# A change to a kernel

A Trainium2 kernel in raw Bass. Each change is traced through the code before it is run; then its result is given, and at the end why.

## The inputs

From the reference program:

~~~python
D_MODEL = 2048
BATCH = 1
SEQ = 256
DEPTH = 1
MEM_LEN = 256
A_HEADS = 6
A_HEAD_DIM = 128
A_KV_RANK = 256
IDX_HEADS = 16
IDX_DIM = 64
TOPK_MAX = 256
Q_BLOCK = 128
B_HEADS = 12
B_KV_HEADS = 2
B_HEAD_DIM = 64
WINDOW = 128
BAND_BLOCK = 128
C_HEADS = 4
C_HEAD_DIM = 128
NUM_BUCKETS = 32
MAX_DISTANCE = 128
EPS = 1e-6
A_WIDTH = A_HEADS * A_HEAD_DIM
B_WIDTH = B_HEADS * B_HEAD_DIM
B_KV_WIDTH = B_KV_HEADS * B_HEAD_DIM
C_WIDTH = C_HEADS * C_HEAD_DIM
N_BRANCH = 3
IN_SIZES = (A_WIDTH, A_KV_RANK, IDX_HEADS * IDX_DIM, IDX_DIM, IDX_HEADS, A_WIDTH,
            B_WIDTH, B_KV_WIDTH, B_KV_WIDTH, B_WIDTH,
            C_WIDTH, C_WIDTH,
            N_BRANCH * D_MODEL)
IN_COLS = sum(IN_SIZES)
N_META = 16
POOL_WIDTH = D_MODEL // 2
POOL_WINDOWS = (2, 4, 8, 16)
N_POOL_GROUPS = len(POOL_WINDOWS)
POOL_GROUP_DIM = POOL_WIDTH // N_POOL_GROUPS
CONV_WIDTH = D_MODEL // 2
CONV_KERNEL = 31
D_FF = 4 * D_MODEL
IN_COLS_2 = POOL_WIDTH + 2 * CONV_WIDTH + 2 * D_MODEL
def setup_inputs(seed=0):
    out = dict(first_inputs(seed))
    for name, value in second_inputs(seed + 1).items():
        if name != "x":
            out[name + "_2"] = value
    return out
def setup_inputs(seed=0):
    import zlib
    import numpy as np
    out = dict(_drawn_inputs(seed))
    spreads = {}
    factors = {'norm_g': 2.907,
     'kv_norm_g': 8.0,
     'idx_k_ln_g': 4.277,
     'idx_k_ln_b': 7.786,
     'q_norm_a': 8.0,
     'k_norm_a': 8.0,
     'q_norm_b': 8.0,
     'k_norm_b': 8.0,
     'sinks_b': 200.0,
     'mem_norm_g': 8.0,
     'q_norm_c': 8.0,
     'k_norm_c': 8.0,
     'gate_bias': 8.0,
     'b_dw_2': 200.0,
     'conv_ln_b_2': 200.0,
     'meta_2': 6.211,
     'g_pre_mix_2': 8.0,
     'pool_scale_2': 8.0,
     'conv_ln_g_2': 64.0,
     'g_post_mix_2': 8.0,
     'g_pre_mlp_2': 8.0,
     'g_post_mlp_2': 8.0}
    for name, (base, spread) in spreads.items():
        noise = np.random.default_rng([zlib.crc32(name.encode()), seed]).standard_normal(out[name].shape)
        drawn = base * np.exp(spread * noise) if base else spread * noise
        out[name] = __import__('jax').numpy.asarray(drawn.astype(out[name].dtype))
    for name, factor in factors.items():
        out[name] = (out[name] * factor).astype(out[name].dtype)
    return out
~~~

## The kernel

This version passes the check below. Parts that the changes do not touch are left out, as marked.

~~~python
import math
from contextlib import ExitStack
import numpy as np
import concourse.bass as bass
from concourse import mybir
F32 = mybir.dt.float32
F32R = mybir.dt.float32r
ALU = mybir.AluOpType
ACT = mybir.ActivationFunctionType
AX = mybir.AxisListType.X
P = 128
D = 2048
KT = D // P
T = 256
META = 16
TM = T + META
A_HEADS, B_HEADS, C_HEADS = 6, 12, 4
IDX_HEADS, IDX_DIM, B_DIM = 16, 64, 64
# ... lines 19 to 30 left out
ROW = 512
SLAB = 4
STAGES = 8
COPIES = 16
PAIRS = 4
# ... lines 36 to 75 left out
def repeat(eng, count, unroll, body, chain=None, links=0):
# ... lines 77 to 92 left out
    def __init__(self, w, col0, slabs, rhs, ready=None, width=None, cols=GROUP, stride=GROUP, row0=0, rows=None, fine=False):
        self.w, self.col0, self.slabs, self.rhs, self.width, self.cols, self.stride, self.row0 = w, col0, slabs, rhs, width, cols, stride, row0
        self.ready, self.rows, self.by_rows, self.fine = ready, rows, cols == ROW, fine
class Job:
    def __init__(self, steps, parts, unroll, by_tile=0, in_turns=False):
        self.steps, self.parts, self.unroll, self.by_tile = steps, parts, unroll, by_tile
# ... lines 99 to 102 left out
        self.S = len(self.pieces)
# ... lines 104 to 113 left out
def build(nc, A, out):
    ctx = ExitStack()
    with ctx:
# ... lines 117 to 125 left out
        stage_rows = at("stage_rows", 0, [P, STAGES, 2, ROW])
        high_rows = at("high_rows", 32, [P, PAIRS, 2, ROW], F32R)
        low_rows = at("low_rows", 48, [P, PAIRS, 2, ROW], F32R)
        params = at("params", 64, [P, PARAMS])
        ident = at("ident", 66, [P, P])
# ... lines 131 to 138 left out
        Z = 85
        hT = at("hT", Z, [P, KT, 2, T], F32R)
        late = at("late", Z + 32, [P, 26, T])
        mem_pair = at("mem_pair", Z + 32, [P, KT, 2, T], F32R)
        bkv = at("bkv", Z + 58, [P, 2, 2 * P])
        mem_in = at("mem_in", Z + 64, [P, 2, D])
# ... lines 145 to 204 left out
        aux = ctx.enter_context(nc.psum_tensor("aux", [P, 4, 512], F32))
# ... lines 206 to 222 left out
        landed = [sem(f"landed{s}") for s in range(STAGES)]
        issued, high_done, split_done, used, acc_free = sem("issued"), sem("high_done"), sem("split_done"), sem("used"), sem("acc_free")
        act_link, dve_link, pool_link = sem("act_link"), sem("dve_link"), sem("pool_link")
        S = {}
        def s(name):
            if name not in S:
                S[name] = sem(name)
            return S[name]
        starts = bucket_starts()
        A = {n: (v[0] if v.shape[0] == 1 else v) for n, v in A.items()}
        def column(name, k=0):
            return params[:, COL[name] + k:COL[name] + k + 1]
        RS = {"x": 0, "mem": 2, "ik": 4, "ck": 6, "aq": 14, "ckv": 26, "ak": 28, "cq": 40, "bq": 48, "bk": 72}
# ... lines 236 to 244 left out
        INDEX_AT = {"early": {21: 0, 22: 2, 25: 4, 26: 6, 29: 8, 30: 10}, "late": {0: 12, 1: 14}}
        TOPK_AT = {n: r for r, n in enumerate((3, 5, 6, 8, 9, 11, 12, 14))}
        HEADS = [("A", h) for h in range(A_HEADS)] + [("C", h) for h in range(C_HEADS)] + [("B", h) for h in range(B_HEADS)]
# ... lines 248 to 254 stand in the diff
        META_AT = 4
        UP_B, HEADS_END = 11, 44
        MERGED_AT = {"w_up_b": {UP_B * r + 12: r for r in range(3)}, "w_o": {1: 3}}
        RESIDUAL_AT = {"w_o": {8 * r + 9: r for r in range(3)}, "glu_in": {0: 3}}
        SQUARES_AT = {8: 0, 16: 1, 24: 2, 31: 3}
# ... lines 260 to 269 stand in the diff
            return table.get(n - lag)
        def head_cols(kind, t):
            if kind == "C":
                return t * T, (t + 1) * T
# ... lines 274 to 296 left out
        class Tokens:
            def __init__(self, pair, first):
                self.pair, self.first = pair, first
            def __getitem__(self, at):
                _, k, half, cols = at
                return self.pair[:, k, half, self.first + cols.start:self.first + cols.stop]
        def by_rows(w, col0, slabs, lhs, ready=None):
# ... lines 304 to 315 left out
        for w, b, slabs, before in (("w_up_a", 0, 3, 0), ("w_up_c", 2, 2, 3), ("w_up_b", 1, 3, 5)):
# ... lines 317 to 339 left out
        for name, job in order:
# ... lines 341 to 344 left out
        def load_slab(sp, job, i, u, idx):
            step = i * job.unroll + u
            n, n_static = job.slab(i, u, idx)
            p, _, k, kt, _ = job.pieces[idx]
            slot = n_static % STAGES
            sp.wait_ge(split_done, n + 1)
            sp.sem_inc(issued, 1)
            rows = slice((p.row0 + k) * P, (p.row0 + k + kt) * P)
            src = p.w[rows, bass.ds(p.col0 + step * p.stride, p.cols)] if p.stride else p.w[POOL_ORDER[step], :, :]
            sp.dma_start((stage_rows if p.by_rows else stage)[:, slot, 0:kt, 0:p.cols], src.rearrange("(k p) n -> p k n", p=P)).then_inc(landed[slot], 16)
        def round_high(act, job, i, u, idx):
# ... lines 356 to 358 left out
            act.wait_ge(landed[slot], 16 * (n_static // STAGES + 1) + i * (16 * (job.unroll * job.S // STAGES)))
            act.wait_ge(used, n + 1)
            src, high = (stage_rows, high_rows) if p.by_rows else (stage, w_high)
            act.activation(high[:, pr, 0:kt, 0:p.cols], src[:, slot, 0:kt, 0:p.cols], ACT.Copy).then_inc(high_done, 1)
        def subtract_low(dve, job, i, u, idx):
# ... lines 364 to 366 left out
            dve.wait_ge(high_done, n + 1)
            src, high, low = (stage_rows, high_rows, low_rows) if p.by_rows else (stage, w_high, w_low)
            dve.tensor_tensor(low[:, pr, 0:kt, 0:p.cols], src[:, slot, 0:kt, 0:p.cols],
                              high[:, pr, 0:kt, 0:p.cols].bitcast(F32), ALU.subtract).then_inc(split_done, 1)
        def stream(eng, split, name, body=None, chain=None, links=0, beside=None, lead=None, hold=0, at_once=False):
            job = jobs[name]
            tail = -(-PAIRS // job.S)
            def step(i, u, known):
                for idx, (_, part, _, _, last) in enumerate(job.pieces):
                    ahead = u * job.S + idx + PAIRS
# ... lines 377 to 383 left out
                    elif known:
                        n = job.slab0 + i * job.unroll * job.S + ahead
                        if n < len(stream_of_slabs):
                            j2, s2, idx2 = stream_of_slabs[n]
                            split(eng, j2, s2 // j2.unroll, s2 % j2.unroll, idx2)
                    else:
                        split(eng, job, i, ahead // job.S, ahead % job.S)
                    if last and body and not at_once:
                        body(i, u, part)
                    if beside:
                        beside((i * job.unroll + u) * job.S + idx)
            count = job.steps - tail
            looped = 0 if beside or count // job.unroll < 2 else count // job.unroll * job.unroll
            if looped:
                repeat(eng, looped, job.unroll, lambda i, u: step(i, u, False), chain, links * job.unroll)
            for n in range(looped, job.steps):
                step(n // job.unroll, n % job.unroll, True)
        def by_tile(pe, job, i, u):
            pieces = list(enumerate(job.pieces))[-job.by_tile:]
            for t in range(2):
                for idx, (p, part, k0, kt, _) in pieces:
                    n, n_static = job.slab(i, u, idx)
                    pr = n_static % PAIRS
                    _, bank, _ = job.group(i, u, part)
                    if t == 0:
                        if p.ready:
                            name, before = p.ready
                            pe.wait_ge(s(name), before + (k0 + kt + 1) // 2)
                        pe.wait_ge(split_done, STAGES + n + 1)
                    bk = acc[:, 2 * bank + t, 0:p.cols]
                    for k in range(kt):
                        final = k0 + k == sum(p.slabs) - 1
                        high, low = high_rows[:, pr, k, 0:p.cols], low_rows[:, pr, k, 0:p.cols]
                        x_high, x_low = (p.rows[:, k0 + k, half, t * P:(t + 1) * P] for half in range(2))
                        pe.matmul(bk, x_high, high, start=False, stop=False)
                        pe.matmul(bk, x_high, low, start=False, stop=False)
                        mm = pe.matmul(bk, x_low, high, start=False, stop=final)
                    if t == 1:
# ... lines 422 to 428 stand in the diff
                        by_tile(pe, job, i, u)
                    continue
                n, n_static = job.slab(i, u, idx)
                g, bank, _ = job.group(i, u, part)
                if k0 == 0:
# ... lines 434 to 444 stand in the diff
                        bk = acc[:, 2 * bank + t, 0:p.cols]
                        x_high, x_low = (p.rows[:, k0 + k, half, t * P:(t + 1) * P] for half in range(2))
                        pe.matmul(bk, x_high, high, start=first, stop=False)
                        pe.matmul(bk, x_high, low, start=False, stop=False)
                        mm = pe.matmul(bk, x_low, high, start=False, stop=final)
                for ks, j in [(range(a, min(a + (2 if halved else kt), kt)), j) for a in range(0, kt, 2 if halved else kt)
                              for j in range(0 if p.rows else p.cols // P)]:
                    bk = acc[:, 2 * bank + j, :]
                    if halved and j == 0:
                        name, before = p.ready
# ... lines 455 to 457 left out
                    if p.width:
                        for k in ks:
                            first, final = k0 + k == 0, last and k == kt - 1
                            a, b = p.rhs(k0 + k if p.stride else 2 * POOL_ORDER[u] + k)
                            dst = bk[:, 0:p.width]
                            pe.matmul(dst, tile(w_high, k), b, start=first, stop=False)
                            pe.matmul(dst, tile(w_low, k), a, start=False, stop=False)
                            mm = pe.matmul(dst, tile(w_high, k), a, start=False, stop=final)
# ... lines 466 to 471 left out
                    for k in ks[1 if opened else 0:]:
                        mm = pe.matmul(bk, tile(w_high, k), p.rhs(k0 + k)[0], start=False, stop=last and k == kt - 1, skip_group_check=True)
                mm.then_inc(used, 1)
                if beside:
                    beside((i * job.unroll + u) * job.S + idx)
        def group_done(eng, job, i, u, part=0):
# ... lines 478 to 486 left out
        def _(sp):
# ... lines 488 to 490 left out
            def load_rows(group, members, name_of_sem):
                at_row = 0
                for name, n in members:
                    sp.dma_start(prow[at_row:at_row + n, group, :], rows(name)).then_inc(s(name_of_sem), 16)
                    at_row += n
                return at_row
            def other_params():
                at_row = load_rows(1, ROWS1, "params_in")
                for name in HALF_ROWS:
                    for half in range(2):
                        sp.dma_start(prow[at_row:at_row + 1, 1, half * 64:half * 64 + 64], A[name].rearrange("(a n) -> a n", a=1)).then_inc(s("params_in"), 16)
                    at_row += 1
                taps = A["w_dw_2"].rearrange("t (c n) -> (t c) n", n=P)
                for half in range(2):
                    sp.dma_start(prow[0:DW_ROWS // 2, 2 + half, :], taps[half * DW_ROWS // 2:(half + 1) * DW_ROWS // 2, :]).then_inc(s("params_in"), 16)
                sp.dma_start(relb[:], A["rel_bias"]).then_inc(s("params_in"), 16)
                sp.dma_start(sinks, A["sinks_b"].partition_broadcast(P)).then_inc(s("sinks_in"), 16)
            x_of_rows = A["x"][0] if A["x"].shape[0] == 1 else A["x"]
            for name in names:
                job = jobs[name]
# ... lines 511 to 517 stand in the diff
                            for c in X_AFTER[n]:
                                cols = slice(c * 512, (c + 1) * 512)
                                sp.dma_start(x_in[:, :, cols], xr[:, cols].rearrange("(t p) d -> p t d", p=P)).then_inc(s("x_in"), 16)
                        if n == 9:
                            other_params()
                    continue
                repeat(sp, job.steps, job.unroll, lambda i, u: [load_slab(sp, job, i, u, idx) for idx in range(job.S)])
            for e in range(8):
                t, r = e // 4, e % 4
                sp.wait_ge(s("rows_ready"), e + 1)
                sp.dma_start(out[0, t * P:(t + 1) * P, r * ROW:(r + 1) * ROW], y_rows[:, t, r * ROW:(r + 1) * ROW]).then_inc(s("stored"), 16)
            sp.wait_ge(s("stored"), 16 * 8)
        @block.gpsimd
        def _(pool):
            link = Chain(pool, pool_link)
            link(pool.memset(ones[:], 1.0))
            pool.sem_inc(s("ones_made"), 1)
            link(pool.memset(ident[:], 0.0))
            link(pool.affine_select(out=ident[:], in_=ident[:], compare_op=ALU.not_equal, fill=1.0, base=0,
                                    pattern=[[-1, P]], channel_multiplier=1))
            pool.sem_inc(s("ident_made"), 1)
# ... lines 539 to 542 left out
            pool.sem_inc(s("consts"), 1)
# ... lines 544 to 550 left out
            for r in range(P // COPIES):
                first = r * COPIES
                pool.wait_ge(used, PAIRS + jobs["early"].slab0 + READ_AT + 2 * r)
                pool.dma_start(toep[first:first + COPIES, :, :],
                               bass.AP(bias_dram, P - 1 - first, [[3 * P - 1, COPIES], [3 * P * COPIES, NB], [1, T]])).then_inc(s("toep_in"), 16)
# ... lines 556 to 604 left out
            for q, g in enumerate(POOL_ORDER):
# ... lines 606 to 615 left out
                pool.sem_inc(s("windowed"), 1)
# ... lines 617 to 620 left out
            for e in range(6):
                r, t = e // 2, e % 2
                v = y_rows[:, t, r * ROW:(r + 1) * ROW]
                pool.wait_ge(s("row_squared"), e + 1)
                pool.tensor_tensor(v, v, gain_rows[:, r * ROW:(r + 1) * ROW], ALU.mult).then_inc(s("y_scaled"), 1)
        @block.scalar
        def _(act):
            def rounding(name, body=None, beside=None, at_once=False):
# ... lines 629 to 635 stand in the diff
                act.activation(r, r, ACT.Sqrt).then_inc(s("chain_root"), 1)
            def chain_root(c):
                a, b = CHAINS[c]
# ... lines 639 to 645 stand in the diff
            def row_squares(src, kind, t, done):
# ... lines 647 to 657 stand in the diff
                act.wait_ge(s("chain_done"), 2)
                act.wait_ge(acc_free, 2 + group)
                for t in range(2):
                    act.activation(dst[:, t, :], banks[:, t, :], ACT.Copy, scale=rs_col("mem", t)).then_inc(s("mem_rows"), 1)
# ... lines 662 to 668 stand in the diff
                    if n == 5:
                        act.wait_ge(s("x_in"), 64)
                    else:
                        act.wait_ge(s("input_squared"), 1)
                    row_squares(x_in, "x", n - 5, "input_squared")
                if n == 7:
                    chain_root(0)
                if n in (8, 9):
# ... lines 677 to 683 stand in the diff
                    act.wait_ge(s("params_copied"), 5)
                if 10 <= n < 14:
                    for q in (2 * (n - 10), 2 * (n - 10) + 1):
# ... lines 687 to 693 left out
            stream(act, round_high, "mem_kv", beside=beside_mem, lead=lead_mem)
# ... lines 695 to 725 left out
            def index_steps(name, n):
                first = stages(INDEX_AT[name], n, 0)
# ... lines 728 to 732 left out
            def head_steps(name, n):
                unit = stages(TURN_AT[name], n, 0)
                if unit is not None:
# ... lines 736 to 745 left out
                    act.activation(dst, turned_banks[:, 0:w], ACT.Copy).then_inc(s("probs_copied"), len(unit))
# ... lines 747 to 762 left out
            def turned_keys(dst, bank, gain, turned, count, done):
                act.wait_ge(s(turned), count)
                act.activation(dst, aux[:, bank, :].rearrange("p (a t) -> p a t", a=2), ACT.Copy, scale=gain).then_inc(s(done), 1)
            def beside_early(n):
# ... lines 767 to 777 left out
                if n == 17:
                    for a in range(2):
                        act.activation(ckv_pair[:, a, 0, :], early[:, E_CKV + a, :], ACT.Copy, scale=column("kv_norm_g", a)).then_inc(s("ckv_high"), 1)
# ... lines 781 to 783 left out
            def kv_body(i, u, part):
# ... lines 785 to 790 left out
                for t in range(2):
                    act.activation(kv_rows[:, t, r * ROW:(r + 1) * ROW], banks[:, t, :], ACT.Copy, scale=rs_col("ckv", t)).then_inc(s("kv_rows"), 1)
# ... lines 793 to 864 left out
            def high_scaled(pair, q, bank, first_col, gain, turned_sem, done):
                act.wait_ge(s(turned_sem), q + 1)
                for a in range(2):
                    k = 2 * q + a
                    act.activation(pair[:, k, 0, first_col:first_col + T], aux[:, bank, a * T:(a + 1) * T], ACT.Copy,
                                   scale=column(gain, k)).then_inc(s(done), 1)
# ... lines 871 to 888 left out
                head_steps("w_up_c", n)
            gate_groups("w_up_a", 0, 3, lambda n: head_steps("w_up_a", n))
            gate_groups("w_up_c", 4, 5, beside_up_c)
# ... lines 892 to 933 left out
            def layer_norm_steps(n):
# ... lines 935 to 944 left out
                if q is not None:
                    act.wait_ge(s("conv_scaled"), q + 1)
                    for k in (2 * q, 2 * q + 1):
                        act.activation(square[:, q % 2, (k % 2) * T:(k % 2 + 1) * T], conv[:, k, :], ACT.Sigmoid,
                                       bias=column("conv_ln_b_2", k), scale=column("conv_ln_g_2", k)).then_inc(s("conv_sig"), 1)
                        act.wait_ge(s("conv_sig"), k + 1)
                        act.activation(conv[:, k, :], conv[:, k, :], ACT.Identity,
                                       bias=column("conv_ln_b_2", k), scale=column("conv_ln_g_2", k)).then_inc(s("conv_affine"), 1)
            def conv_high(q):
# ... lines 954 to 956 left out
                act.activation(conv_pair[:, 2 * q:2 * q + 2, 0, :], conv[:, 2 * q:2 * q + 2, :], ACT.Copy).then_inc(s("conv_high"), 1)
            def sigmoid_rows(dst, banks, done, count):
                for t in range(2):
                    act.activation(dst[t], banks[:, t, :], ACT.Sigmoid, scale=rs_1[:, t:t + 1]).then_inc(s(done), 1)
                act.wait_ge(s(done), count)
                act.sem_inc(acc_free, 1)
            def gate_b_body(i, u, part):
                r = 4 * i + u
                banks, group = group_done(act, jobs["conv_gates"], i, u, part)
                if part == 1:
                    for a in range(2):
                        k = 2 * POOL_ORDER[r] + a
                        act.activation(y_pair[:, k, 0, :], banks[:, a, 0:T], ACT.Copy, scale=column("pool_scale_2", k)).then_inc(s("y_high"), 1)
# ... lines 970 to 991 left out
            def mixed_squares(banks, r, t):
# ... lines 993 to 995 left out
                act.activation(square[:, t, 0:ROW], banks[:, t, :], ACT.Square, accum_out=sums_2[:, t, r:r + 1]).then_inc(s("mix_squared"), 1)
# ... lines 997 to 1019 left out
            stream(act, round_high, "w_o_2", mixed_body, beside=beside_wo_2, lead=last_mixed)
# ... lines 1021 to 1025 left out
            def square_residual(n):
                if n < 8:
# ... lines 1028 to 1030 left out
                    act.activation(square[:, t, 0:ROW], h_rows[:, t, r * ROW:(r + 1) * ROW], ACT.Square,
                                   accum_out=sums_3[:, t, r:r + 1]).then_inc(s("h2_squared"), 1)
            def last_down(i, u, part):
                r = 2 * i + u
                for t in range(2):
# ... lines 1036 to 1039 left out
                    act.activation(square[:, e % 2, 0:ROW], y_rows[:, t, r * ROW:(r + 1) * ROW], ACT.Square,
                                   accum_out=row_sums[:, t, r:r + 1]).then_inc(s("row_squared"), 1)
                    if r == 3:
                        act.wait_ge(s("chain_var"), 11 + t)
                        act.activation(out_rs[:, t:t + 1], out_rs[:, t:t + 1], ACT.Sqrt).then_inc(s("chain_root"), 1)
            for q in range(4):
                rounding(f"w_up{q}", beside=square_residual if q == 0 else None)
# ... lines 1047 to 1057 stand in the diff
                for _ in range(count):
                    pe.transpose(aux[:, bank, P:2 * P], ident[:], ident[:])
            pe.sem_inc(used, PAIRS)
            pe.wait_ge(s("ident_made"), 1)
            keep_running(5, 2)
            pe.wait_ge(s("consts"), 1)
            pe.wait_ge(s("params0_in"), 16 * len(ROWS0))
            pe.transpose(aux[:, 3, 0:N0], prow[0:N0, 0, :], ident[0:N0, 0:N0]).then_inc(s("params_turned"), 1)
            def turn_unit(src, q, first):
                if q >= 4:
                    pe.wait_ge(s("pair_ready"), first + q - 3)
                for a in range(2):
                    k = 2 * q + a
# ... lines 1071 to 1084 stand in the diff
                if n == 9:
                    pe.wait_ge(s("pair_ready"), 8)
                    pe.wait_ge(s("params_in"), 16 * (len(ROWS1) + 2 * len(HALF_ROWS) + 3))
                    for q, (c0, w) in enumerate(PARAM_GROUPS[1:]):
                        pe.transpose(aux[:, 3, q * P:q * P + w], prow[0:w, 1 + q, :], ident[0:w, 0:w])
                    pe.transpose(aux[0:NB, 3, 3 * P:3 * P + BUCKETS], relb[:], ident[0:BUCKETS, 0:BUCKETS]).then_inc(s("params_turned"), 1)
                if 10 <= n < 14:
                    if n == 10:
                        pe.wait_ge(s("x_scaled"), 2)
                    for q in (2 * (n - 10), 2 * (n - 10) + 1):
# ... lines 1095 to 1101 stand in the diff
                    head_sums(i)
            def head_sums(i):
                kind, r = SQUARED[i]
# ... lines 1105 to 1110 left out
                for t in range(2):
                    for a in range(1 if kind == "ik" else 2):
                        v = square[:, i % 2, a * T + t * P:a * T + (t + 1) * P]
                        if kind == "ik":
                            mm = pe.matmul(aux[:, 1, base + t:base + t + 1], v[0:IDX_DIM, :], ones[0:IDX_DIM, 0:1], start=True, stop=True)
                        elif kind == "ckv":
                            mm = pe.matmul(aux[:, 1, base + t:base + t + 1], v, ones[:, 0:1], start=(a == 0), stop=(a == 1))
                        elif kind == "bq":
                            c = base + t * B_HEADS + 2 * (2 * r + a)
                            mm = pe.matmul(aux[:, 1, c:c + 2], v, halves[:], start=True, stop=True)
                        else:
                            c = base + t * (A_HEADS if kind == "aq" else C_HEADS) + 2 * r + a
                            mm = pe.matmul(aux[:, 1, c:c + 1], v, ones[:, 0:1], start=True, stop=True)
                mm.then_inc(s("summed"), 1)
            def turn_keys(rows, bank, p, done):
                for a in range(2):
                    h = 2 * p + a
                    for t in range(2):
                        mm = pe.transpose(aux[:, bank, (2 * a + t) * P:(2 * a + t + 1) * P], rows[:, t, h * P:(h + 1) * P], ident[:])
                mm.then_inc(s(done), 1)
            def index_steps(name, n):
                first = stages(INDEX_AT[name], n, 0)
                for h in () if first is None else (first, first + 1):
# ... lines 1134 to 1141 left out
            def beside_early(n):
                if n == 1:
# ... lines 1144 to 1146 left out
                    for t in range(2):
                        mm = pe.transpose(aux[:, 2, t * P:(t + 1) * P], ikw[:, t * P:(t + 1) * P], ident[:])
                    mm.then_inc(s("iw_turned"), 1)
                sum_steps("early", n)
                if n == 6:
                    pe.wait_ge(s("ik_diag"), 2)
                    for t in range(2):
                        mm = pe.matmul(aux[:, 1, t * P:(t + 1) * P], ones[:], k_diag[:, t, :], start=True, stop=True)
                    mm.then_inc(s("ik_spread"), 1)
# ... lines 1156 to 1163 left out
            def unit_logits(unit):
# ... lines 1165 to 1171 left out
                for h in unit:
# ... lines 1173 to 1184 left out
                    for t in range(2):
                        lo, hi = head_cols(kind, t)
                        mm = pe.matmul(aux[:, logits_bank(h), lo:hi], q[:, t * P:(t + 1) * P], k[:, 0:hi - lo], start=True, stop=True)
                    mm.then_inc(s("qk"), 1)
            def turn_probs(unit):
# ... lines 1190 to 1195 left out
                for h in unit:
                    l, w = logits_of(h)
                    for c in range(w // P):
                        mm = pe.transpose(turned_banks[:, at:at + P], l[:, c * P:(c + 1) * P], ident[:])
                        at += P
                mm.then_inc(s("probs_turned"), len(unit))
            def weigh_values(unit):
# ... lines 1203 to 1205 left out
                for h in unit:
# ... lines 1207 to 1217 left out
                    if kind == "C":
                        for t in range(2):
                            for st in range(2):
                                at = (2 * t + st) * P
                                mm = pe.matmul(dst[:, t * P:(t + 1) * P], v[:, st, lo:hi], p[:, at:at + P], start=(st == 0), stop=(st == 1))
                    else:
                        pe.matmul(dst[:, 0:P], v[:, 0, lo:hi], p[:, 0:P], start=True, stop=True)
                        pe.matmul(dst[:, P:T], v[:, 0, lo:hi], p[:, P:2 * P], start=True, stop=False)
                        mm = pe.matmul(dst[:, P:T], v[:, 1, lo:hi], p[:, 2 * P:3 * P], start=False, stop=True)
# ... lines 1227 to 1232 left out
            def beside_late(name):
                def steps(n):
# ... lines 1235 to 1245 left out
                    if n == 55:
                        pe.wait_ge(s("bk_scaled"), 1)
                        for t in range(2):
                            mm = pe.transpose(aux[:, 1, t * P:(t + 1) * P], bkv[:, t, 0:P], ident[:])
# ... lines 1250 to 1257 left out
            products("w_up_c", lambda n: head_steps("w_up_c", n))
            def turn_rows(rows, q, bank, done):
                for a in range(2):
                    k = 2 * q + a
                    for t in range(2):
                        mm = pe.transpose(aux[:, bank, (2 * a + t) * P:(2 * a + t + 1) * P], rows[:, t, k * P:(k + 1) * P], ident[:])
# ... lines 1264 to 1275 left out
            def residual_turn(name, n):
# ... lines 1277 to 1280 left out
                for q in (2 * r, 2 * r + 1):
                    if q >= 2:
                        pe.wait_ge(s("pair_ready"), 16 + q - 1)
                    turn_rows(h_rows, q, 2 + q % 2, "h1_turned")
            def beside_wo(n):
                merged_turn("w_o", n)
                if n == META_AT:
                    pe.wait_ge(s("meta_in"), 16)
                    pe.wait_ge(s("merged_ready"), 8)
                    for k in range(KT):
                        mm = pe.transpose(aux[:, 0, k * META:(k + 1) * META], meta_in[:, k * P:(k + 1) * P], ident[0:META, 0:META])
                    mm.then_inc(s("meta_turned"), 1)
                residual_turn("w_o", n)
            def beside_values(n):
                residual_turn("glu_in", n)
                if n == 2:
                    pe.wait_ge(s("diag"), 3)
                    pe.matmul(aux[:, 1, 0:META], ones[0:META, :], meta_diag[:], start=True, stop=True)
                    for t in range(2):
                        mm = pe.matmul(aux[:, 1, META + t * P:META + (t + 1) * P], ones[:], diag[:, t, :], start=True, stop=True)
                    mm.then_inc(s("rstd_spread"), 1)
# ... lines 1302 to 1326 left out
            def turn_tile(q, t):
                for a in range(2):
                    k = 2 * q + a
                    mm = pe.transpose(aux[:, q % 4, (2 * a + t) * P:(2 * a + t + 1) * P], h_rows[:, t, k * P:(k + 1) * P], ident[:])
                return mm
            def turn_h2(r):
                pe.wait_ge(s("h2_rows"), 2 * r + 2)
                for q in (2 * r, 2 * r + 1):
                    pe.wait_ge(s("pair_ready"), 24 + q - 3)
# ... lines 1336 to 1348 left out
        def _(dve):
            link = Chain(dve, dve_link)
            dve.sem_inc(split_done, STAGES)
            dve.sem_inc(acc_free, 2)
            dve.wait_ge(s("params_turned"), 1)
            dve.tensor_copy(params[:, 0:N0], aux[:, 3, 0:N0]).then_inc(s("params_copied"), 1)
            dve.wait_ge(s("params_copied"), 1)
            def other_params():
                dve.wait_ge(s("params_turned"), 2)
                for q, (c0, n) in enumerate(PARAM_GROUPS[1:]):
                    dve.tensor_copy(params[:, c0:c0 + n], aux[:, 3, q * P:q * P + n]).then_inc(s("params_copied"), 1)
                dve.tensor_copy(relT[:], aux[0:NB, 3, 3 * P:3 * P + BUCKETS]).then_inc(s("params_copied"), 1)
                dve.wait_ge(s("params_copied"), 5)
            def bias_rows(eighth):
                dve.wait_ge(s("consts"), 1)
                for b in range(eighth * BUCKETS // 8, (eighth + 1) * BUCKETS // 8):
                    lo = T - starts[b + 1]
                    hi = T - starts[b]
                    mm = dve.tensor_scalar(brow[:, lo:hi], zrow[:, lo:hi], relT[:, b:b + 1], None, ALU.add)
                if eighth < 7:
                    return
                mm.then_inc(s("bias_rows"), 1)
# ... lines 1371 to 1374 left out
            def chain_var(c, *parts):
                for kind, first, src, inv_d, eps in parts:
                    n = src.shape[-1]
                    link.put(dve.tensor_scalar(rs[:, RS[kind] + first:RS[kind] + first + n], src, inv_d, eps, ALU.mult, ALU.add))
                dve.wait_ge(dve_link, link.n)
                dve.sem_inc(s("chain_var"), 1)
            def chain_inverse(c):
# ... lines 1382 to 1384 left out
                dve.sem_inc(s("chain_done"), 1)
            def own(kind, n):
                return sq[:, RS[kind]:RS[kind] + n]
# ... lines 1388 to 1403 stand in the diff
            def fold_into(name, dst, tile0=0, done=None):
                job = jobs[name]
                def body(i, u, part):
                    banks, group = group_done(dve, job, i, u)
                    g = i * job.unroll + u
                    dve.wait_ge(acc_free, 2 + group)
# ... lines 1410 to 1416 stand in the diff
                    dve.wait_ge(s("input_squared"), 2)
                    chain_var(0, ("x", 0, own("x", 2), 1.0 / D, EPS))
                    chain_inverse(0)
                    for t in range(2):
                        dve.tensor_scalar(x_in[:, t, :], x_in[:, t, :], rs_col("x", t), None, ALU.mult).then_inc(s("x_scaled"), 1)
                if n == 9:
                    other_params()
                    for i, (a, b) in enumerate((("q_norm_a", "k_norm_a"), ("q_norm_c", "k_norm_c"), ("q_norm_b", "k_norm_b"))):
                        link(dve.tensor_tensor(k_gain[:, i:i + 1], column(a), column(b), ALU.mult))
                if n == 12:
                    for half in range(2):
                        dve.tensor_scalar(center[:, half * 64:half * 64 + 64], ident[0:64, 0:64], 1.0 / IDX_DIM, None, ALU.subtract).then_inc(s("center"), 1)
# ... lines 1429 to 1431 left out
                if n == 12:
                    dve.wait_ge(s("input_squared"), 4)
                    chain_var(1, ("mem", 0, own("mem", 2), 1.0 / D, EPS))
                if n == 13:
                    chain_inverse(1)
            stream(dve, subtract_low, "mem_kv", None, link, 0, beside_mem, lead_mem)
# ... lines 1438 to 1445 left out
            def index_steps(name, n):
                first = stages(INDEX_AT[name], n, 0)
                if first == 0:
                    link(dve.memset(score[:], 0.0))
                for h in () if first is None else (first, first + 1):
# ... lines 1451 to 1457 left out
                if first == IDX_HEADS - 2:
                    dve.wait_ge(s("idx_added"), 2 * IDX_HEADS)
                    dve.sem_inc(s("scored"), 1)
# ... lines 1461 to 1473 left out
            def head_logits(h):
# ... lines 1475 to 1477 left out
                products = aux[:, logits_bank(h), :]
# ... lines 1479 to 1507 left out
                dve.sem_inc(s("logits"), 1)
# ... lines 1509 to 1639 left out
                dve.sem_inc(s("pair_ready"), 1)
# ... lines 1641 to 1674 left out
                head_steps("w_up_c", n)
# ... lines 1676 to 2031 left out
~~~

## The check

Each version is built for the chip and then run in the instruction-level simulator with its race detector on. The run must end, and the outputs must be finite and agree with the reference within bounds. A version can fail by a data race, a semaphore race, a deadlock, NaN or inf, wrong values, a read of memory that it has not written, or a refusal by the build. The simulator fills memory that was never written with NaN and refuses most reads of bytes that still belong to an earlier tile.

## Change 1, to the kernel above

~~~diff
--- before.py
+++ after.py
@@ -248,7 +248,7 @@
         UNITS = [(h,) for h in range(A_HEADS + C_HEADS)] + [(h, h + 1) for h in range(A_HEADS + C_HEADS, len(HEADS), 2)]
         PLACES = {"late": (0, [(17 + 4 * i, 21 + 4 * i, 25 + 4 * i) for i in range(6)]),
                   "w_up_a": (6, [(1, 5, 9), (5, 9, 13), (9, 13, 18), (13, 20, 23), (20, 25, 28), (25, 31, 34), (31, 36, 39)]),
-                  "w_up_c": (13, [(3, 10, 13), (10, 14, 17), (14, 20, 23)])}
+                  "w_up_c": (13, [(3, 10, 13), (10, 15, 18), (15, 21, 24)])}
         def unit_table(stage):
             return {name: {at[stage]: UNITS[first + i] for i, at in enumerate(places)} for name, (first, places) in PLACES.items()}
         LOGITS_AT, TURN_AT, VALUES_AT = unit_table(0), unit_table(1), unit_table(2)
@@ -260,10 +260,10 @@
         MIXED_AT = {"conv_out": {4 * r + 5: r for r in range(3)}, "w_o_2": {1: 3}}
         SILU_AT = {48: 0, 50: 1, 53: 2}
         LATE = {"late": 0, "bkv": 24, "late2": 28}
-        MEM_AFTER = {1: [(4, 256, 512)], 2: [(1, 512, 1024)], 3: [(2, 1024, 1536)], 5: [(3, 1536, 2048)]}
+        MEM_AFTER = {0: [(4, 256, 512)], 2: [(1, 512, 1024)], 3: [(2, 1024, 1536)], 5: [(3, 1536, 2048)]}
         X_AFTER = {5: (0,), 6: (1,), 7: (2, 3)}
-        def mem_units(n):
-            return (n + 2,) if n < 6 else ()
+        def mem_units(n, ahead):
+            return (n + ahead,) if n + ahead < 8 else ()
         def rs_col(kind, i=0):
             return rs[:, RS[kind] + i:RS[kind] + i + 1]
         def stages(table, n, lag):
@@ -422,7 +422,7 @@
                         mm.then_inc(used, 1)
                 if t == 0:
                     mm.then_inc(s("tile0_done"), 1)
-        def multiply(pe, job, i, u, beside=None):
+        def multiply(pe, job, i, u, beside=None, first_slab=None):
             for idx, (p, part, k0, kt, last) in enumerate(job.pieces):
                 if job.by_tile and i * job.unroll + u == job.steps - 1 and idx >= job.S - job.by_tile:
                     if idx == job.S - job.by_tile:
@@ -434,11 +434,15 @@
                     pe.wait_ge(acc_free, g + 1)
                 pr = n_static % PAIRS
                 halved = p.fine and (i, u, idx) == (0, 0, 0)
-                if p.ready and not halved:
+                by_k = first_slab if idx == 0 else None
+                if p.ready and not halved and not by_k:
                     name, before = p.ready
                     pe.wait_ge(s(name), before + ((0 if p.stride else 2 * u) + k0 + kt + 1) // 2)
-                pe.wait_ge(split_done, STAGES + n + 1)
+                if not by_k:
+                    pe.wait_ge(split_done, STAGES + n + 1)
                 for k in range(kt if p.rows else 0):
+                    if by_k:
+                        by_k(k)
                     first, final = k0 + k == 0, last and k == kt - 1
                     high, low = (v[:, pr, k, 0:p.cols] for v in ((high_rows, low_rows) if p.by_rows else (w_high, w_low)))
                     for t in range(2):
@@ -511,7 +515,12 @@
                 if name == "mem_kv":
                     xr = x_of_rows
                     for n in range(2 * job.S):
-                        load_slab(sp, job, 0, n // job.S, n % job.S)
+                        if n == 0:
+                            for k in range(2):
+                                sp.dma_start(stage_rows[:, 0, k, :], A["w_mem_kv"][k * P:(k + 1) * P, 0:ROW]).then_inc(s("first_in") if k == 0 else landed[0], 16)
+                            sp.sem_inc(issued, 1)
+                        else:
+                            load_slab(sp, job, 0, n // job.S, n % job.S)
                         for c, lo, hi in MEM_AFTER.get(n, ()):
                             sp.dma_start(mem_in[:, :, lo:hi], A["mem"][:, lo:hi].rearrange("(t p) d -> p t d", p=P)).then_inc(s(f"mem_in{c}"), 16)
                         if n in X_AFTER:
@@ -629,7 +638,8 @@
                 stream(act, round_high, name, body, beside=beside, at_once=at_once)
             head_count = [0]
             act.dma_start(prow[0:N0, 0, :], A["mem_norm_g"].rearrange("(a n) -> a n", n=P)).then_inc(s("params0_in"), 16)
-            act.dma_start(mem_in[:, :, 0:256], A["mem"][:, 0:256].rearrange("(t p) d -> p t d", p=P)).then_inc(s("mem_in0"), 16)
+            act.dma_start(mem_in[:, :, 0:P], A["mem"][:, 0:P].rearrange("(t p) d -> p t d", p=P)).then_inc(s("mem_in0"), 16)
+            act.dma_start(mem_in[:, :, P:2 * P], A["mem"][:, P:2 * P].rearrange("(t p) d -> p t d", p=P)).then_inc(s("mem_in5"), 16)
             def root():
                 r = rstd[:, 0:T]
                 act.wait_ge(s("chain_var"), 8)
@@ -639,7 +649,7 @@
                 act.wait_ge(s("chain_var"), c + 1)
                 act.activation(rs[:, a:b], rs[:, a:b], ACT.Sqrt).then_inc(s("chain_root"), 1)
             def high_unit(pair, gain, q, first):
-                act.wait_ge(s("turned_pe"), first + q + 1)
+                act.wait_ge(s("turned_pe"), first + q + 2)
                 for a in range(2):
                     k = 2 * q + a
                     act.activation(pair[:, k, 0, :], aux[:, q % 4, a * T:(a + 1) * T], ACT.Copy, scale=column(gain, k)).then_inc(s("pair_high"), 1)
@@ -647,11 +657,18 @@
                 act.activation(junk[:], src[:, t, :], ACT.Square, accum_out=sq[:, RS[kind] + t:RS[kind] + t + 1]).then_inc(s(done), 1)
             act.wait_ge(s("ones_made"), 1)
             act.activation(rs[:, 0:1], ones[:, 0:1], ACT.Sqrt)
-            for q in range(4):
+            act.wait_ge(s("first_in"), 16)
+            act.activation(high_rows[:, 0, 0, :], stage_rows[:, 0, 0, :], ACT.Copy).then_inc(s("pair_high"), 1)
+            act.wait_ge(s("params_copied"), 1)
+            act.wait_ge(s("turned_pe"), 1)
+            act.activation(mem_pair[:, 0, 0, :], aux[:, 0, 0:T], ACT.Copy, scale=column("mem_norm_g", 0)).then_inc(s("pair_high"), 1)
+            act.wait_ge(landed[0], 16)
+            act.activation(high_rows[:, 0, 1, :], stage_rows[:, 0, 1, :], ACT.Copy).then_inc(high_done, 1)
+            act.wait_ge(s("turned_pe"), 2)
+            act.activation(mem_pair[:, 1, 0, :], aux[:, 3, 0:T], ACT.Copy, scale=column("mem_norm_g", 1)).then_inc(s("pair_high"), 1)
+            for q in range(1, 4):
                 round_high(act, jobs["mem_kv"], 0, 0, q)
-                if q == 0:
-                    act.wait_ge(s("params_copied"), 1)
-                if q < 2:
+                if q < 3:
                     high_unit(mem_pair, "mem_norm_g", q, 0)
             def mem_evacuate(step, dst):
                 banks, group = group_done(act, jobs["mem_kv"], 0, step)
@@ -662,7 +679,7 @@
                 act.wait_ge(s("mem_rows"), 2 * step + 2)
                 act.sem_inc(acc_free, 1)
             def lead_mem(n):
-                for q in mem_units(n):
+                for q in mem_units(n, 3):
                     high_unit(mem_pair, "mem_norm_g", q, 0)
             def beside_mem(n):
                 if n in (5, 6):
@@ -677,7 +694,7 @@
                     act.wait_ge(s("input_squared"), 2)
                     if n == 9:
                         act.wait_ge(s("input_squared"), 3)
-                    for c in range(5):
+                    for c in range(6):
                         act.wait_ge(s(f"mem_in{c}"), 16)
                     row_squares(mem_in, "mem", n - 8, "input_squared")
                 if n == 10:
@@ -1047,11 +1064,11 @@
                 rounding(f"w_down{q}", last_down if q == 3 else None)
         @block.tensor
         def _(pe):
-            def products(name, beside=None):
+            def products(name, beside=None, first=None):
                 job = jobs[name]
                 if beside:
                     for step in range(job.steps):
-                        multiply(pe, job, step // job.unroll, step % job.unroll, beside)
+                        multiply(pe, job, step // job.unroll, step % job.unroll, beside, None if step else first)
                     return
                 repeat(pe, job.steps, job.unroll, lambda i, u: multiply(pe, job, i, u))
             def keep_running(count, bank):
@@ -1071,14 +1088,27 @@
                     for t in range(2):
                         mm = pe.transpose(aux[:, q % 4, (2 * a + t) * P:(2 * a + t + 1) * P], src[:, t, k * P:(k + 1) * P], ident[:])
                 mm.then_inc(s("turned_pe"), 1)
-            for q in range(2):
-                keep_running(6 if q else 11, 2)
-                pe.wait_ge(s(f"mem_in{4 * q}"), 16)
-                turn_unit(mem_in, q, 0)
+            keep_running(5, 2)
+            for k in range(2):
+                pe.wait_ge(s("mem_in5" if k else "mem_in0"), 16)
+                if k == 1:
+                    pe.wait_ge(s("params_copied"), 1)
+                for t in range(2):
+                    mm = pe.transpose(aux[:, 3 * k, t * P:(t + 1) * P], mem_in[:, t, k * P:(k + 1) * P], ident[:])
+                mm.then_inc(s("turned_pe"), 1)
+            keep_running(8, 2)
+            def first_products(k):
+                if k == 0:
+                    pe.wait_ge(s("first_unit"), 2)
+                    return
+                pe.wait_ge(s("mem_in4"), 16)
+                turn_unit(mem_in, 1, 0)
+                pe.wait_ge(split_done, STAGES + 1)
+                pe.wait_ge(s("pair_ready"), 1)
             def beside_mem(n):
-                for q in mem_units(n):
+                for q in mem_units(n, 2):
                     if q == 3:
-                        pe.wait_ge(s("params_copied"), 1)
+                        pe.wait_ge(s("pair_ready"), 1)
                     if q % 2 == 0:
                         pe.wait_ge(s(f"mem_in{q // 2}"), 16)
                     turn_unit(mem_in, q, 0)
@@ -1095,7 +1125,7 @@
                         if q == 3:
                             pe.wait_ge(s("params_copied"), 5)
                         turn_unit(x_in, q, 8)
-            products("mem_kv", beside_mem)
+            products("mem_kv", beside_mem, first_products)
             products("ikw")
             def sum_steps(name, n):
                 for i in SUM_AT[name].get(n, ()):
@@ -1388,16 +1418,25 @@
             def sums(kind, n):
                 return aux[:, 1, SUMS[kind]:SUMS[kind] + n]
             def low_unit(pair, gain, q, first):
-                dve.wait_ge(s("pair_high"), 2 * (first + q) + 2)
+                dve.wait_ge(s("pair_high"), 2 * (first + q) + 3)
                 for a in range(2):
                     k = 2 * q + a
                     link.put(dve.scalar_tensor_tensor(out=pair[:, k, 1, :], in0=aux[:, q % 4, a * T:(a + 1) * T], scalar=column(gain, k),
                                                       in1=pair[:, k, 0, :].bitcast(F32), op0=ALU.mult, op1=ALU.subtract))
                 dve.wait_ge(dve_link, link.n)
                 dve.sem_inc(s("pair_ready"), 1)
-            for q in range(4):
+            for k in range(2):
+                if k == 0:
+                    dve.wait_ge(s("pair_high"), 1)
+                else:
+                    dve.wait_ge(high_done, 1)
+                dve.tensor_tensor(low_rows[:, 0, k, :], stage_rows[:, 0, k, :], high_rows[:, 0, k, :].bitcast(F32), ALU.subtract).then_inc(s("first_unit") if k == 0 else split_done, 1)
+                dve.wait_ge(s("pair_high"), k + 2)
+                dve.scalar_tensor_tensor(out=mem_pair[:, k, 1, :], in0=aux[:, 3 * k, 0:T], scalar=column("mem_norm_g", k),
+                                         in1=mem_pair[:, k, 0, :].bitcast(F32), op0=ALU.mult, op1=ALU.subtract).then_inc(s("first_unit") if k == 0 else s("pair_ready"), 1)
+            for q in range(1, 4):
                 subtract_low(dve, jobs["mem_kv"], 0, 0, q)
-                if q < 2:
+                if q < 3:
                     low_unit(mem_pair, "mem_norm_g", q, 0)
             def splitting(name, body, links=0, beside=None, at_once=False):
                 stream(dve, subtract_low, name, body, link, links, beside, at_once=at_once)
@@ -1410,7 +1449,7 @@
                     fold(dve, dst[:, bass.ds(tile0 + g * 2, 2), :], banks).then_inc(acc_free, 1)
                 return body
             def lead_mem(n):
-                for q in mem_units(n):
+                for q in mem_units(n, 3):
                     low_unit(mem_pair, "mem_norm_g", q, 0)
             def beside_mem(n):
                 if n == 7:
~~~

### Trace

1. The diff, in order.
- `PLACES["w_up_c"]`: the last two units move by one slab; table keys only.
- `MEM_AFTER`: `mem_in4` (columns 256:512) goes out after slab 0, not slab 1.
- `mem_units(n, ahead)` gets an offset.
- `multiply`: a `first_slab` callback replaces the `p.ready` and `split_done` waits of the first piece.
- SP: slab 0 of `mem_kv` becomes two DMAs into `stage_rows[:, 0, k, :]`, on `first_in` and `landed[0]`.
- ACT: `mem_in` columns 0:256 are split over `mem_in0` and `mem_in5`. Unit 0 is done per k tile, with `pair_high` and `turned_pe` renumbered. The prologue now covers units 1 and 2. The squares wait on six semaphores.
- PE: tile 0 is turned into aux bank 0, tile 1 into bank 3, and unit 1 inside the first slab.
- DVE: the first slab and unit 0 go per tile, using `first_unit`, `split_done` and `pair_ready`.

2. Shapes. Does the first slab have exactly two k tiles? `stage_rows` is `[P, STAGES, 2, ROW]` and `load_slab` fills `0:kt`, so kt is at most 2. The old prologue paired slab q with unit q, and eight units cover KT = 16. The manual DMAs take rows 0:128 and 128:256, columns 0:512, and `multiply` reads both tiles. The job construction is left out, but S = 8 and kt = 2 fit every printed count.

3. Landing. `first_in` reaches 16 for tile 0, and ACT waits for that before its copy. Tile 1 puts 16 on `landed[0]`, and ACT waits for 16. Slab 8 reuses slot 0 and waits on `landed[0]` for 32, so one +16 for the first use is still right. Could slab 8 overwrite slot 0 early? SP waits `split_done` 9 there. The DVE subtract of tile 1 makes 8 + 1 = 9, after the tile 0 subtract on the same strict FIFO queue. Both follow the ACT reads through `pair_high` 1 and `high_done` 1. The dropped wait for slab 0 was `split_done` 1, with nothing earlier in the slot. `issued` still gets one increment.

4. `turned_pe` is 1 after tile 0, 2 after tile 1, 3 after unit 1, 4 after unit 2 and 9 after unit 7. `high_unit` waits `first + q + 2`: 3 for q = 1, 9 for q = 7, and 10 for x unit 0, which PE reaches with its tenth increment. The last x unit needs 17 and gets 17.

5. `pair_high`: the tile 0 weight copy gives 1, `mem_pair` tile 0 gives 2, tile 1 gives 3. Tile 1's weight copy goes to `high_done`. Unit 1 ends at 5, unit 7 at 17, x unit 0 at 19. `low_unit` waits `2 * (first + q) + 3`: 5, 17, 19. Whether left-out lines wait on this count cannot be seen; the printed residual turns use `h1_turned`.

6. DVE tile 0: wait `pair_high` 1, subtract, `first_unit` 1; wait 2, low part, `first_unit` 2. Tile 1: wait `high_done` 1, subtract, `split_done` 9; wait `pair_high` 3, low part, `pair_ready` 1. PE takes tile 0 only at `first_unit` 2, which implies both high parts through DVE's waits. For tile 1 it waits `split_done` 9 and `pair_ready` 1. Every operand of the twelve matmuls is covered. The gain column was copied before: DVE waits on its own copy and ACT waits `params_copied` 1.

7. PSUM banks. Parameter rows sit in aux bank 3, read by DVE. Does PE write tile 1 there too soon? `if k == 1:` waits `params_copied` 1. Tile 0 in bank 0 is read by ACT, then by DVE after `pair_high` 2; ACT may be in bank 3 by then, a separate bank. DVE reads bank 3 only after `pair_high` 3. The Trainium skill (PSUM — Partial Sum Buffer) says that two engines collide on one bank and quadrant even when both read, so these waits matter, and each is present. Unit 1 goes to bank 1, unit 2 to bank 2, where `keep_running(8, 2)` is earlier PE work. Unit 3 returns to bank 3 after `pair_ready` 1, raised by the last reader of tile 1 there. Unit 4 returns to bank 0 after `pair_ready` 1, and unit 7 to bank 3 after `pair_ready` 4.

8. Does the deeper prologue deadlock? ACT: slab 1, unit 1, slab 2, unit 2, slab 3. Unit 1 needs `turned_pe` 3, which PE issues at k = 1 of slab 0 before its waits there; its only input is `mem_in4`, loaded by an SP that has waited on nothing. Unit 2 needs `turned_pe` 4, from `beside_mem(0)`, after slab 0's products, which need only step 6's work. DVE splits slab 1, handles unit 1, then slab 2 and unit 2, matching ACT's order.

9. In the loop, `lead_mem(0)` handles unit 3, turned at PE `beside_mem(1)` after slab 1. Slab 1 needs `split_done` 10 and `pair_ready` 2, both from the prologue. A middle trip: `lead_mem(3)` wants unit 6, turned after slab 4, which needs unit 4 (lead 1) and slab 4's split, issued at trip 0. The exact place of `lead` in `stream` is left out; either side of the split at trip 3 leaves slab 4 already issued. PE unit 6 waits `pair_ready` 3, from the prologue. The last is `lead_mem(4)`, unit 7, turned in `beside_mem(5)`; at n = 5, 5 + 3 = 8 stops. PE covers units 2 to 7 for n = 0 to 5. No unit is missed or repeated.

10. Memory columns. Tile 0 waits `mem_in0`, tile 1 `mem_in5`, unit 1 `mem_in4` (256:512), units 2, 4 and 6 wait `mem_in1`, `mem_in2`, `mem_in3` before the first of each pair. The squares wait 0 to 5. Each semaphore has one DMA, so no wait can be filled by another transfer.

11. `PLACES`. Logits fall at 3, 10, 15, turns at 10, 15, 21, values at 13, 18, 24. The old sequence was L0, L1/T0, V0, L2/T1, V1, T2, V2; the new order is the same. All engines use the same tables. The body of `beside_up_c` and much of `head_steps` are left out.

12. Legality. ACT and DVE write SBUF, read one PSUM input each at most, and `high_rows` and `low_rows` stay F32R. Three more semaphore names are made; the total cannot be formed. The first piece alone gets the callback, since `None if step else first` and `idx == 0` limit it.

13. Forecast: no fault follows from printed lines. The riskiest new access is the tile 1 transpose into bank 3, closed by PE's `params_copied` wait before it and by the `pair_ready` 1 wait before unit 3 reuses it. Remaining risk is in left-out waits on renumbered semaphores and in the shifted head places. The version is expected to pass.

Verdict before the run: it passes the check (chance of passing: 80 in 100).

### Result

The version passed the check.

## Why change 1 passed

A near version failed with a data race:

~~~text
PsumBankConflict: PSUM bank conflict (core 0): PE WRITE(aux) and the earlier Activation READ(aux) both use PSUM bank 4, partitions 0-31, and nothing orders them: the earlier instruction is Activation instruction #6 and engine PE is only synchronized with Activation instructions through #0.
Prior Instruction I-3005 : ACT Activation wait:S[turned_pe]>=1 out=[dt.float32r@mem_pair_67_set:[[8192, 128], [1, 256]]] in=[dt.float32@aux_set:[[2048, 128], [1, 256]], 0, dt.float32@params_55_set:[[354, 128], [1, 1]], 0] func=ActivationFunctionType.Copy  update:S[pair_high]++1
[cut]
~~~

From that version to this one:

~~~diff
--- before.py
+++ after.py
@@ -666,5 +666,5 @@
             act.activation(high_rows[:, 0, 1, :], stage_rows[:, 0, 1, :], ACT.Copy).then_inc(high_done, 1)
             act.wait_ge(s("turned_pe"), 2)
-            act.activation(mem_pair[:, 1, 0, :], aux[:, 0, T:2 * T], ACT.Copy, scale=column("mem_norm_g", 1)).then_inc(s("pair_high"), 1)
+            act.activation(mem_pair[:, 1, 0, :], aux[:, 3, 0:T], ACT.Copy, scale=column("mem_norm_g", 1)).then_inc(s("pair_high"), 1)
             for q in range(1, 4):
                 round_high(act, jobs["mem_kv"], 0, 0, q)
@@ -1092,6 +1092,8 @@
             for k in range(2):
                 pe.wait_ge(s("mem_in5" if k else "mem_in0"), 16)
+                if k == 1:
+                    pe.wait_ge(s("params_copied"), 1)
                 for t in range(2):
-                    mm = pe.transpose(aux[:, 0, (2 * k + t) * P:(2 * k + t + 1) * P], mem_in[:, t, k * P:(k + 1) * P], ident[:])
+                    mm = pe.transpose(aux[:, 3 * k, t * P:(t + 1) * P], mem_in[:, t, k * P:(k + 1) * P], ident[:])
                 mm.then_inc(s("turned_pe"), 1)
             keep_running(8, 2)
@@ -1107,5 +1109,5 @@
                 for q in mem_units(n, 2):
                     if q == 3:
-                        pe.wait_ge(s("params_copied"), 1)
+                        pe.wait_ge(s("pair_ready"), 1)
                     if q % 2 == 0:
                         pe.wait_ge(s(f"mem_in{q // 2}"), 16)
@@ -1431,5 +1433,5 @@
                 dve.tensor_tensor(low_rows[:, 0, k, :], stage_rows[:, 0, k, :], high_rows[:, 0, k, :].bitcast(F32), ALU.subtract).then_inc(s("first_unit") if k == 0 else split_done, 1)
                 dve.wait_ge(s("pair_high"), k + 2)
-                dve.scalar_tensor_tensor(out=mem_pair[:, k, 1, :], in0=aux[:, 0, k * T:(k + 1) * T], scalar=column("mem_norm_g", k),
+                dve.scalar_tensor_tensor(out=mem_pair[:, k, 1, :], in0=aux[:, 3 * k, 0:T], scalar=column("mem_norm_g", k),
                                          in1=mem_pair[:, k, 0, :].bitcast(F32), op0=ALU.mult, op1=ALU.subtract).then_inc(s("first_unit") if k == 0 else s("pair_ready"), 1)
             for q in range(1, 4):
~~~

The riskiest place is the per-tile turning of the first memory unit. PE raises `turned_pe` to 1 after tile 0, so ACT may start reading aux while PE goes on to transpose tile 1.

In the near version both tiles went to `aux[:, 0, ...]`. The message names that pair: a PE write of aux in PSUM bank 4 against the ACT read that waited `turned_pe` 1, with nothing ordering PE after it. Different columns did not help. The Trainium skill's PSUM page gives the rule: different engines must be kept apart per bank and quadrant, not per address.

Here tile 1 goes to `aux[:, 3 * k, t * P:(t + 1) * P]`, bank 3 of aux, so ACT and DVE can read tile 0 in bank 0 meanwhile. Bank 3 first held the turned parameter rows, which DVE copies out; PE's `if k == 1:` wait on `params_copied` 1 orders the write after that read. ACT and DVE stay apart by `pair_high`: DVE reads bank 0 after 2 and bank 3 after 3. The bank is reused by unit 3 only after `pe.wait_ge(s("pair_ready"), 1)`, which DVE's last read of tile 1 raises.

The passing kernel before the change raised `turned_pe` once per unit, after all four transposes of the bank.

The trace in hindsight. Step 7 decided it: it follows bank 0, bank 3, the `params_copied` wait and the reuse by unit 3. The recounts of `turned_pe` (1, 2, 3, 9, 17), `pair_high` (3, 5, 17, 19) and `split_done` 9 hold.

Step 7's wait for unit 4 holds too: `turn_unit` with `q >= 4` waits `first + q - 3`, which is 1 for unit 4. Step 1 is inexact in one place: of the last two units in `PLACES["w_up_c"]`, the first keeps its logits at 10 and moves only its turn and values, as the places listed in step 11 show. No conclusion rests on it.

Step 2 inferred kt and S from printed uses, and steps 5, 9 and 11 leaned on left-out lines. The pass settles those doubts for the simulator; a chip run is not run.

To carry over. When a unit is split so that its consumer may start after the first part, check that the producer's next part goes to another PSUM bank or quadrant, or waits for the consumer's reads of the first part, and that the earlier readers and the next writer of the bank and quadrant it goes to are both ordered by a wait.
